# A change to a kernel

A Trainium2 kernel in raw Bass. Each change is traced through the code before it is run; then its result is given, and at the end why.

## The inputs

From the reference program:

~~~python
D_MODEL = 1024
BATCH = 1
SEQ = 256
DEPTH = 1
DILATED_PATTERNS = ((128, 1), (512, 4), (2048, 16))
N_GROUPS = len(DILATED_PATTERNS)
HEADS_PER_GROUP = 4
N_HEADS_A = N_GROUPS * HEADS_PER_GROUP
HEAD_DIM = 128
QKV_WIDTH = N_HEADS_A * HEAD_DIM
ATTN_OUT = HEADS_PER_GROUP * HEAD_DIM
CONV_DIM = D_MODEL
CONV_WIDTH = 31
D_FF = 2816
FFN_CONV_WIDTH = 3
N_BUCKETS = 32
MAX_DISTANCE = 2048
IN_WIDTH = 3 * QKV_WIDTH + 2 * CONV_DIM + 2 * D_MODEL
RMS_EPS = 1e-6
LN_EPS = 1e-5
NEG_INF = -1e30
CHUNK = 64
Q_BLOCK = 128
D_A = D_MODEL // 2
N_A = 64
H_A = D_A // N_A
LORA_W = max(32, int(round(1.8 * D_A ** 0.5 / 32)) * 32)
LORA_A = max(32, int(round(1.8 * D_A ** 0.5 / 32)) * 32)
LORA_G = max(32, int(round(0.6 * D_A ** 0.8 / 32)) * 32)
LNX_EPS = 64e-5
D_B = D_MODEL // 2
HD_B = 64
H_B = D_B // HD_B
D_FF_2 = ((8 * D_MODEL // 3 + 255) // 256) * 256
SHIFT_COLS = 3 * D_A + LORA_W + LORA_A + LORA_G
FOX_COLS = 3 * D_B + H_B
_drawn_inputs = setup_inputs
def setup_inputs(seed=0):
    out = dict(first_inputs(seed))
    for name, value in second_inputs(seed + 1).items():
        if name != "x":
            out[name + "_2"] = value
    return out
def setup_inputs(seed=0):
    import zlib
    import numpy as np
    out = dict(_drawn_inputs(seed))
    spreads = {}
    factors = {'b_gate': 7.942,
     'conv_ln_b': 3.286,
     'ffn_conv_b': 3.199,
     'ffn1_norm_2': 4.361,
     'mix_norm_2': 3.067,
     'rwkv_w_up_2': 8.0,
     'rwkv_a0_2': 8.0,
     'rwkv_k_k_2': 53.776,
     'rwkv_k_a_2': 6.026,
     'rwkv_lnx_g_2': 33.593,
     'rwkv_lnx_b_2': 64.0,
     'fox_f_bias_2': 2.793,
     'fox_q_norm_2': 8.0,
     'fox_k_norm_2': 8.0,
     'ffn2_norm_2': 4.808}
    for name, (base, spread) in spreads.items():
        noise = np.random.default_rng([zlib.crc32(name.encode()), seed]).standard_normal(out[name].shape)
        drawn = base * np.exp(spread * noise) if base else spread * noise
        out[name] = __import__('jax').numpy.asarray(drawn.astype(out[name].dtype))
    for name, factor in factors.items():
        out[name] = (out[name] * factor).astype(out[name].dtype)
    return out
~~~

## The kernel

This version passes the check below. Parts that the changes do not touch are left out, as marked.

~~~python
import math
from contextlib import ExitStack
import numpy as np
import concourse.bass as bass
from concourse import mybir
F32 = mybir.dt.float32
F32R = mybir.dt.float32r
ALU = mybir.AluOpType
ACT = mybir.ActivationFunctionType
AX = mybir.AxisListType
P = 128
T = 256
# ... lines 13 to 62 left out
    def value(self, name):
        return self.count.get(name, 0)
    def one(self, name):
        self.count[name] = self.count.get(name, 0) + 1
        return 1
def block_pair(nc, inp, out, scratch, shifted):
    ctx = ExitStack()
    with ctx:
        S = Signals(nc, ctx)
        def sb(name, shape, dt=F32):
            return ctx.enter_context(nc.sbuf_tensor(name, shape, dt))
        bank = [ctx.enter_context(nc.psum_tensor(f"bank{b}", [P, 512], F32)) for b in range(8)]
# ... lines 75 to 81 left out
        ident, ones, head_ones = sb("ident", [P, P]), sb("ones", [P, P]), sb("head_ones", [P, P])
        par = sb("par", [P, 5 * P])
        eps = sb("eps", [P, 4])
# ... lines 85 to 199 left out
        def gate_source(k, i):
            g, _, _, _ = ffn_sources(k)
            return g.rearrange("a (k p) c -> p (a k) c", p=P)[:, :, bass.ds(i * 256, 256)]
        def val_source(k, i):
            _, v, _, off = ffn_sources(k)
            return v.rearrange("a (k p) c -> p (a k) c", p=P)[:, :, bass.ds(i * 256 + off, 256)]
        def down_source(k, i):
            _, _, d, _ = ffn_sources(k)
# ... lines 208 to 302 left out
        bank_of, reads, times = {}, {}, [0] * 3
        for n in [*range(A_PA), *range(B0, B_RP)]:
            bank_of[n] = n % 3
            times[n % 3] += 1
            reads[n] = times[n % 3]
# ... lines 308 to 341 left out
            g.tensor_copy(head_pick[:, 6:8], head_ones[:, 0:P:HD]).then_inc(S["pool_step"], told.one("pool_step"))
# ... lines 343 to 350 left out
                g.tensor_copy(eye[a:b, :], ident[a:b, a:b]).then_inc(S["pool_step"], told.one("pool_step"))
# ... lines 352 to 663 left out
        def act_mixer(told, act, a, split, spread, state):
# ... lines 665 to 671 left out
            a.activation(small[:, 62:63], ones[:, 0:1], ACT.Tanh)
# ... lines 673 to 702 left out
            a.activation(z, z, ACT.Ln, bias=ones[32:32 + NH, 0:1], scale=1.0).then_inc(
                S["forget_log"], told.one("forget_log"))
            a.activation(small[:, 62:63], ones[:, 0:1], ACT.Sqrt)
            split(B0 + 7)
            act.wait_ge(S["head_sums"], 1)
            a.activation(head_rows, bank[3][0:64, 256:384], ACT.Sqrt, bias=eps[0:64, 3:4], scale=1.0).then_inc(
# ... lines 709 to 747 left out
            for k, (src, e) in enumerate(((fq, 0), (fk, 0), (y_t, 2))):
# ... lines 749 to 756 left out
                a.activation(head_rows, bank[3][0:64, 256:384], ACT.Sqrt, bias=eps[0:64, e:e + 1], scale=1.0 / HD).then_inc(
# ... lines 758 to 802 left out
        def dve_mixer(told, dve, v, split, diagonals, out_bank, state):
# ... lines 804 to 843 left out
            v.tensor_scalar(nabs, z, -1.0, None, ALU.mult).then_inc(S["dve_step"], told.one("dve_step"))
# ... lines 845 to 870 left out
            v.tensor_scalar(z, z, 0.0, None, ALU.min).then_inc(S["dve_step"], told.one("dve_step"))
            dve.wait_ge(S["dve_step"], told.value("dve_step"))
            v.tensor_tensor(nabs, nabs, z, ALU.subtract).then_inc(S["dve_step"], told.one("dve_step"))
            dve.wait_ge(S["dve_step"], told.value("dve_step"))
            v.tensor_tensor_scan(forget[rows_f, :], ones[rows_f, 0:1].to_broadcast([NH, T]), nabs, 0.0, ALU.mult,
# ... lines 876 to 886 left out
            v.tensor_tensor(flat(rate), flat(rate), flat(kk), ALU.mult).then_inc(S["dve_step"], told.one("dve_step"))
# ... lines 888 to 963 left out
                    v.tensor_tensor(state_t, state_t, src, ALU.add).then_inc(S["dve_step"], told.one("dve_step"))
# ... lines 965 to 1074 left out
                        v.tensor_tensor(o, o, pairs(p), ALU.mult).then_inc(S["dve_step"], told.one("dve_step"))
# ... lines 1076 to 1084 left out
                    v.tensor_tensor(gb, gb, pairs(4 + p), ALU.mult).then_inc(S["dve_step"], told.one("dve_step"))
# ... lines 1086 to 1106 left out
        def _(sp):
# ... lines 1108 to 1118 left out
                    sp.dma_start(dst, src).then_inc(S[f"w_landed{slot}"], 16)
            first = raw[0][:, :].rearrange("p (k c) -> p k c", k=NT)
            for q in range(4):
                c = slice(256 * q, 256 * (q + 1))
                sp.dma_start(x[:, :, c], inp["x"].rearrange("a (t p) d -> p (a t) d", p=P)[:, :, c]).then_inc(
                    S[f"x_landed{q}"], 16)
                sp.dma_start(first[:, 2 * q:2 * q + 2, :], chunks[0][0][0][:, 2 * q:2 * q + 2, :]).then_inc(
                    S[FIRST_PARTS[q]], 16)
            second = raw[1][:, :].rearrange("p (k c) -> p k c", k=NT)
            for h in range(2):
                sp.dma_start(second[:, 4 * h:4 * h + 4, :], chunks[1][0][0][:, 4 * h:4 * h + 4, :]).then_inc(
                    S["w_landed1" if h else "w_half_landed"], 16)
            for n in range(2, RING):
                load(n, n % RING, chunks[n])
            sp.wait_ge(S["par_cleared"], 1)
            for at, (group, row, lo, ap) in enumerate(staged[1 + ON_ACT:]):
                if at in (8, 16):
                    n = RING + at // 8 - 1
                    load(n, n % RING, chunks[n])
                n, c = ap.shape
                sp.dma_start(par_in[row:row + n, group, lo:lo + c], ap).then_inc(S["rest_landed"], 16)
            sp.dma_start(heads[0:BUCKETS, 0:GROUPS * HPG], inp["rel_bias"]).then_inc(S["rest_landed"], 16)
            gains = {A_WO: inp["norm_mix_post"][0, :], ffn_at[0] + 12: inp["norm_ffn_post"][0, :],
                     ffn_at[2] + 12: inp["final_norm_2"]}
            for n in range(RING + 2, TOTAL):
                load(n, n % RING, chunks[n])
                if n in gains:
                    gain = gains[n]
                    sp.dma_start(token_gain, bass.AP(gain.tensor, gain.offset, [[0, P], [1, D]])).then_inc(
                        S["gain_landed"], 16)
            for t in range(TT):
                for h in range(2):
                    sp.wait_ge(S["out_low" if h == 0 else "out_high"], t + 1)
                    sp.dma_start(out[0, t * P:(t + 1) * P, 512 * h:512 * (h + 1)],
                                 out_t[:, t, 512 * h:512 * (h + 1)]).then_inc(S["out_stored"], 16)
            sp.wait_ge(S["out_stored"], 16 * 2 * TT)
        runs = bucket_runs()
        UNITS = HPG * TT
        SCALE = HEAD ** -0.5
        def tap(side, i, m, k):
            return par[:, bass.ds(i * 2 + (rows["ffn_conv_w"] + k * 2 * FT + side * FT + m), 1)]
        def tap_bias(side, i, m):
            return par[:, bass.ds(i * 2 + (rows["ffn_conv_b"] + side * FT + m), 1)]
        @block.gpsimd
        def _(pool):
            told = Count()
            g = nc.gpsimd
            def diagonal(v, base, pattern, name=None):
                done = name or "pool_step"
                g.affine_select(out=v, in_=v, compare_op=ALU.not_equal, fill=1.0, base=base,
                                pattern=pattern, channel_multiplier=1).then_inc(S[done], told.one(done))
                pool.wait_ge(S[done], told.value(done))
            g.memset(par_in, 0.0).then_inc(S["par_cleared"], told.one("par_cleared"))
            pool.wait_ge(S["par_cleared"], told.value("par_cleared"))
            g.memset(ident[:], 0.0).then_inc(S["pool_step"], told.one("pool_step"))
            pool.wait_ge(S["pool_step"], told.value("pool_step"))
            diagonal(ident[:], 0, [[-1, P]], "constants")
            g.memset(eps[:, 0:1], 1e-6).then_inc(S["pool_step"], told.one("pool_step"))
# ... lines 1177 to 1184 stand in the diff
            g.memset(table[0:HPG], NEG).then_inc(S["pool_step"], told.one("pool_step"))
            pool.wait_ge(S["pool_step"], told.value("pool_step"))
            exact = BUCKETS // 2
            diagonal(onehot[0:BUCKETS, T - exact:T], 1 - exact, [[1, exact]])
            for b, near, far in runs:
                diagonal(onehot[0:BUCKETS, T - 1 - far:T - near], -b, [[0, far - near + 1]])
            g.memset(head_ones[:], 0.0).then_inc(S["pool_step"], told.one("pool_step"))
            pool.wait_ge(S["pool_step"], told.value("pool_step"))
            g.memset(head_ones[0:HD, 0:HD], 1.0).then_inc(S["pool_step"], told.one("pool_step"))
            pool.wait_ge(S["pool_step"], told.value("pool_step"))
            g.memset(head_ones[HD:P, HD:P], 1.0).then_inc(S["pool_step"], told.one("pool_step"))
            pool.wait_ge(S["pool_step"], told.value("pool_step"))
            g.memset(c_pad[:, :, 0:PAD], 0.0).then_inc(S["constants"], told.one("constants"))
            pool.wait_ge(S["constants"], told.value("constants"))
            def split(n):
                pool.wait_ge(S["w_hi"], n + 1)
                g.tensor_tensor(w_lo[n % RING][:, :], raw[n % RING][:, :], w_hi[n % RING][:, :].bitcast(F32),
                                ALU.subtract).then_inc(S["w_lo_pool"], told.one("w_lo_pool"))
            src = bass.AP(scratch.tensor, scratch.offset + P - 1, [[384, GROUPS * HPG], [-1, P], [1, T]])
            for n in range(3, BY_POOL):
                split(n)
                if n == 7:
                    pool.wait_ge(S["table_ready"], GROUPS)
                    pool.dma_start(scratch.rearrange("g h d -> h g d"), table[0:HPG]).then_inc(S["bias_moved"], 16)
                if n == 9:
                    pool.wait_ge(S["bias_moved"], 16)
                    pool.dma_start(shifted, src).then_inc(S["bias_moved"], 16)
                if n == 12:
                    pool.wait_ge(S["bias_moved"], 32)
                    pool.dma_start(bias_t, shifted.rearrange("h p c -> p h c")).then_inc(S["bias_moved"], 16)
            pool.wait_ge(S["tap_done"], 6 * CONV_W)
            g.tensor_tensor(sq[:, 0, :], flat(conv[:, 0:2, :]), flat(conv[:, 2:4, :]), ALU.add).then_inc(
                S["pool_step"], told.one("pool_step"))
            pool.wait_ge(S["pool_step"], told.value("pool_step"))
            g.tensor_tensor(sq[:, 0, :], sq[:, 0, :], flat(conv[:, 4:6, :]), ALU.add).then_inc(
                S["pool_step"], told.one("pool_step"))
            pool.wait_ge(S["pool_step"], told.value("pool_step"))
            g.tensor_tensor(sq[:, 1, 0:T], sq[:, 0, 0:T], sq[:, 0, T:2 * T], ALU.add).then_inc(
                S["tiles_added"], told.one("tiles_added"))
            second_constants(told, pool, g)
            for p in range(1, 4):
                pool.wait_ge(S["sq_ready"], p + 1)
                if p > 1:
                    pool.wait_ge(S["pool_step"], told.value("pool_step"))
                done = "pool_step" if p < 3 else "tiles_added"
                g.tensor_tensor(sq[:, 0, :], sq[:, 0, :], sq[:, p, :], ALU.add).then_inc(S[done], told.one(done))
            pool.wait_ge(S["scores_read"], GROUPS * UNITS)
            for row, part, ap in ((96, 0, inp["rwkv_w_up_2"]), (0, 1, inp["rwkv_a_up_2"]),
                                  (0, 0, inp["rwkv_g_up_2"])):
                k = ap.shape[1]
                pool.dma_start(lora_w[row:row + k, part, :], ap[0]).then_inc(S["lora_landed"], 16)
            def low_of(n):
                pool.wait_ge(S["w_hi"], n + 1)
                pool.wait_ge(S["w_lo"], n - BY_POOL)
                g.tensor_tensor(w_lo[n % RING][:, :], raw[n % RING][:, :], w_hi[n % RING][:, :].bitcast(F32),
                                ALU.subtract).then_inc(S["w_lo"], told.one("w_lo"))
            low_of(LOW_BY_POOL[0])
# ... lines 1242 to 1267 left out
        def _(act):
# ... lines 1269 to 1276 left out
                if n > 2:
                    act.wait_ge(S["chunk_used"], n - 2)
                a.activation(w_hi[slot][:, :], raw[slot][:, :], ACT.Copy).then_inc(S["w_hi"], told.one("w_hi"))
            def square(p, source):
                if 4 * state["norm"] + p - 3 > 0:
                    act.wait_ge(S["sq_used"], 4 * state["norm"] + p - 3)
                a.activation(sq[:, p, :], source, ACT.Square).then_inc(S["sq_ready"], told.one("sq_ready"))
            def root_mean(t, halves, root, signal):
                half, mean, whole = (stat[:, c + t:c + t + 1] for c in (0, 2, 4))
                for h, (source, ready, count) in enumerate(halves):
                    act.wait_ge(S[ready], count)
                    a.activation(sq[:, h, :], source, ACT.Square, accum_out=half if h == 0 else whole).then_inc(
                        S["half_squared"], told.one("half_squared"))
                    act.wait_ge(S["half_squared"], told.value("half_squared"))
                    if h == 0:
                        a.activation(mean, half, ACT.Identity, bias=eps[:, 0:1], scale=1.0 / D).then_inc(
                            S["act_step"], told.one("act_step"))
                        act.wait_ge(S["act_step"], told.value("act_step"))
                a.activation(root, whole, ACT.Sqrt, bias=mean, scale=1.0 / D).then_inc(S[signal], told.one(signal))
            def tile_ready(last, t, h):
                at = 2 * h + t if last in HALF_FIRST else 2 * t + h
                if at == 3:
                    return "chunk_used", last
                return "tile_summed", 3 * TOKEN_ENDS.index(last) + at + 1
            def token_root(t, ready):
                root_mean(t, [(x[:, t, 512 * h:512 * (h + 1)], *ready(t, h)) for h in range(2)],
                          rcol[:, 2 + t:3 + t], "column")
            def root_table():
                a.activation(small[:, 61:62], ones[:, 0:1], ACT.Sqrt)
            def spread():
                state["spread"] += 1
                act.wait_ge(S["spread"], state["spread"])
                a.activation(rstd[:], bank[3][:, 0:T], ACT.Copy).then_inc(S["rstd"], told.one("rstd"))
                act.wait_ge(S["rstd"], told.value("rstd"))
            def high_part(f, gain, ends):
                act.wait_ge(S["x_turned"], state["upd"] * NT + (f // 4 * 4 + 2 * (f % 2) + 2 if ends else f + 1))
                if ends and f % 4 >= 2:
                    act.wait_ge(S["xg_lo"], state["upd"] * NT + f - 2 + 1)
                a.activation(X_hi[:, f, :], turned_place(f, ends), ACT.Copy, scale=gain_col(gain, f)).then_inc(
                    S["xg_hi"], told.one("xg_hi"))
            def x_scaled(gain, ends, ahead):
                for f in range(NT):
                    high_part(f, gain, ends)
                first = 4 * state["upd"] - 4
                for t in range(TT):
                    token_root(t, lambda t, h: ("x_updated", first + (2 * h + t if ends in HALF_FIRST else 2 * t + h) + 1))
                state["upd"] += 1
                split(ahead)
                spread()
            def post_norm(last):
                if last != A_END:
                    root_table()
                for t in range(TT):
                    root_mean(t, [(bank[4 + 2 * t + h][:, :], *tile_ready(last, t, h)) for h in range(2)],
                              stat[:, 6 + t:7 + t], "post_root")
            act.dma_start(gain_in, inp["norm_mix_pre"][0].rearrange("(r c) -> r c", c=P)).then_inc(S["par_landed"], 16)
            act.wait_ge(S["par_cleared"], 1)
# ... lines 1334 to 1340 stand in the diff
                high_part(2 * q, first_gain, 0)
                act.wait_ge(S[FIRST_PARTS[q]], 16)
                c, name = slice(512 * q, 512 * (q + 1)), "w_hi_first" if q < 3 else "w_hi"
                a.activation(w_hi[0][:, c], raw[0][:, c], ACT.Copy).then_inc(S[name], told.one(name))
                high_part(2 * q + 1, first_gain, 0)
            state["upd"] += 1
            for h in range(2):
                c = slice(1024 * h, 1024 * (h + 1))
                name = "w_hi" if h else "w_hi_first"
                act.wait_ge(S["w_landed1" if h else "w_half_landed"], 16)
                a.activation(w_hi[1][:, c], raw[1][:, c], ACT.Copy).then_inc(S[name], told.one(name))
            for t in range(TT):
                token_root(t, lambda t, h: (f"x_landed{2 * h + 1}", 16))
                split(2 + t)
            spread()
            def feed(k):
                b0, before = ffn_at[k], FPAIRS * state["ffn"]
                state["ffn"] += 1
                def taps(side, i, done):
                    for m in range(2):
                        a.activation(acc[:, side, m, :], u_t[:, side, m * T:m * T + T], ACT.Identity,
                                     bias=tap_bias(side, i, m), scale=tap(side, i, m, 2)).then_inc(
                            S[done], told.one(done))
                def gate_part(i):
                    act.wait_ge(S["gate_read"], before + i + 1)
                    if k == 0:
                        taps(0, i, "taps_gate")
                    else:
                        a.activation(act_t, u_t[:, 0], ACT.Silu).then_inc(S["act_gate"], told.one("act_gate"))
                def val_part(i):
                    if k == 0:
                        act.wait_ge(S["val_read"], before + i + 1)
                        taps(1, i, "taps_val")
                        act.wait_ge(S["conv_gate"], 4 * (i + 1))
                        a.activation(act_t, flat(acc[:, 0]), ACT.Gelu_apprx_tanh).then_inc(
                            S["act_gate"], told.one("act_gate"))
                def f_part(i):
                    act.wait_ge(S["f_ready"], before + i + 1)
                    if i >= 2:
                        act.wait_ge(S["chunk_used"], b0 + 3 * i - 1)
                    a.activation(flat(Y_hi[:, 2 * (i % 2):2 * (i % 2) + 2, :]), f_t, ACT.Copy).then_inc(
                        S["f_hi"], told.one("f_hi"))
                gate_part(0)
                split(b0 + 3)
                val_part(0)
                split(b0 + 4)
                f_part(0)
                gate_part(1)
                split(b0 + 5)
                for i in range(1, FPAIRS - 1):
                    val_part(i)
                    split(b0 + 3 * i + 3)
                    f_part(i)
                    split(b0 + 3 * i + 4)
                    gate_part(i + 1)
                    split(b0 + 3 * i + 5)
                val_part(FPAIRS - 1)
# ... lines 1398 to 1442 left out
            for it in range(UNITS):
# ... lines 1444 to 1452 left out
                if it == 3:
                    act.wait_ge(S["sq_used"], 4 * state["norm"] + 4)
                    a.activation(ln_std, bank[3][:, 0:T], ACT.Sqrt, bias=eps[:, 1:2], scale=1.0 / D).then_inc(
# ... lines 1456 to 1516 left out
        def _(dve):
# ... lines 1518 to 1614 left out
            def feed(k):
# ... lines 1616 to 1619 left out
                    for back in (1, 2):
                        for m in range(2):
                            if back == 2:
                                dve.wait_ge(S[done], told.value(done) - 1)
                            o = acc[:, side, m, back:T]
                            v.scalar_tensor_tensor(out=o, in0=u_t[:, side, m * T:m * T + T - back],
                                                   scalar=tap(side, i, m, 2 - back), in1=o, op0=ALU.mult,
                                                   op1=ALU.add).then_inc(S[done], told.one(done))
                def evacuate(side, i, name):
                    chunk = b0 + side if i == 0 else b0 + 3 * i - 1 + side
                    dve.wait_ge(S["chunk_used"], chunk + 1)
                    dve.wait_ge(S["rstd"], state["rstd"])
                    v.tensor_tensor(u_t[:, side].rearrange("p (m t) -> p m t", m=2), pairs(2 * (i % 2) + side),
                                    over(rstd[:], 2), ALU.mult).then_inc(S[name], told.one(name))
                def gate_part(i, low):
                    evacuate(0, i, "gate_read")
                    split(low)
                    if k == 0:
                        dve.wait_ge(S["gate_read"], told.value("gate_read"))
                        convolve(0, i, "conv_gate", "taps_gate")
                def val_part(i):
                    evacuate(1, i, "val_read")
                def val_conv(i):
                    dve.wait_ge(S["val_read"], told.value("val_read"))
                    if k == 0:
                        convolve(1, i, "conv_val", "taps_val")
                        dve.wait_ge(S["conv_val"], told.value("conv_val"))
                def product(i):
                    dve.wait_ge(S["act_gate"], before + i + 1)
                    v.tensor_tensor(f_t, act_t, flat(acc[:, 1]) if k == 0 else u_t[:, 1], ALU.mult).then_inc(
                        S["f_ready"], told.one("f_ready"))
                def low_part(i):
                    dve.wait_ge(S["f_ready"], told.value("f_ready"))
                    dve.wait_ge(S["f_hi"], before + i + 1)
                    y = slice(2 * (i % 2), 2 * (i % 2) + 2)
                    v.tensor_tensor(flat(Y_lo[:, y, :]), f_t, flat(Y_hi[:, y, :]).bitcast(F32),
                                    ALU.subtract).then_inc(S["f_lo"], told.one("f_lo"))
                gate_part(0, b0 + 2)
                val_part(0)
                split(b0 + 3)
                val_conv(0)
                product(0)
                low_part(0)
                gate_part(1, b0 + 4)
                for i in range(1, FPAIRS - 1):
                    val_part(i)
                    split(b0 + 3 * i + 2)
                    val_conv(i)
                    product(i)
                    split(b0 + 3 * i + 3)
                    low_part(i)
                    gate_part(i + 1, b0 + 3 * i + 4)
                split(b0 + 32)
                val_part(FPAIRS - 1)
                val_conv(FPAIRS - 1)
                product(FPAIRS - 1)
                low_part(FPAIRS - 1)
# ... lines 1677 to 1682 stand in the diff
            def first_low(n, c, name, count):
                dve.wait_ge(S[name], count)
                v.tensor_tensor(w_lo[n][:, c], raw[n][:, c], w_hi[n][:, c].bitcast(F32), ALU.subtract).then_inc(
                    S["w_lo_first"], told.one("w_lo_first"))
            for q in range(4):
                low_part(2 * q, first_gain, 0)
                first_low(0, slice(512 * q, 512 * (q + 1)), *(("w_hi_first", q + 1) if q < 3 else ("w_hi", 1)))
                low_part(2 * q + 1, first_gain, 0)
            for h in range(2):
                first_low(1, slice(1024 * h, 1024 * (h + 1)), *(("w_hi_first", 4), ("w_hi", 2))[h])
            first_low(2, slice(0, 2048), "w_hi", 3)
            state["squared"] += 1
            x_norm()
            def parameters():
                dve.wait_ge(S["par_turned"], 2)
                v.tensor_copy(par[:, 0:P], bank[5][:, T:T + P]).then_inc(S["par_ready"], told.one("par_ready"))
                v.tensor_copy(par[:, P:5 * P], bank[7][:, :]).then_inc(S["par_ready"], told.one("par_ready"))
                dve.wait_ge(S["par_ready"], told.value("par_ready"))
                v.tensor_copy(table[0:HPG, 0, T - 1 - SPAN:T], bank[6][0:HPG, T - 1 - SPAN:T]).then_inc(
                    S["table_ready"], told.one("table_ready"))
                r = DILATION[1]
                v.tensor_copy(table[0:HPG, 1, r - 1:T:r], bank[6][0:HPG, T + r - 1:2 * T:r]).then_inc(
                    S["table_ready"], told.one("table_ready"))
                r = DILATION[2]
                v.tensor_copy(table[0:HPG, 2, r - 1:T:r], bank[5][0:HPG, r - 1:T:r]).then_inc(
                    S["table_ready"], told.one("table_ready"))
            taps_left = [(2 * p + m, k) for p in range(NT // 2) for k in range(CONV_W) for m in range(2)]
            def convolve(count):
                for _ in range(min(count, len(taps_left))):
                    t, k = taps_left.pop(0)
                    src, w = c_pad[:, t, k:k + T], col("conv_dw_w", k * NT + t)
                    part = bank[4 + t // 2][:, t % 2 * T:t % 2 * T + T]
                    if k == 0:
                        v.tensor_scalar(part, src, w, col("conv_dw_b", t), ALU.mult, ALU.add).then_inc(
                            S["tap_done"], told.one("tap_done"))
                    else:
                        dve.wait_ge(S["tap_done"], told.value("tap_done") - 1)
                        v.scalar_tensor_tensor(out=conv[:, t, :] if k == CONV_W - 1 else part, in0=src, scalar=w,
                                               in1=part, op0=ALU.mult, op1=ALU.add).then_inc(
                            S["tap_done"], told.one("tap_done"))
            for n in range(A_GA):
                split(n + 2)
                if n < A_QKV:
                    p = n // 2
                    dst = glu[:, n % 2, p % 2, :]
                    out_bank(n, dst.rearrange("p (m t) -> p m t", m=2))
                    if n % 2:
                        dve.wait_ge(S["glu_sigmoid"], p + 1)
                        v.tensor_tensor(c_pad[:, 2 * p:2 * p + 2, PAD:PAD + T],
                                        glu[:, 0, p % 2, :].rearrange("p (m t) -> p m t", m=2),
                                        glu[:, 1, p % 2, :].rearrange("p (m t) -> p m t", m=2), ALU.mult).then_inc(
                            S["dve_step"], told.one("dve_step"))
                        dve.wait_ge(S["dve_step"], told.value("dve_step"))
                elif n < A_QKV + 12:
                    j = n - A_QKV
                    dst = q_t if j < 6 else k_t
                    out_bank(n, dst[:, 2 * (j % 6):2 * (j % 6) + 2, :])
# ... lines 1740 to 1774 left out
            assert all(t >= 6 for t, _ in taps_left)
# ... lines 1776 to 1830 left out
                    v.tensor_tensor(gc, gc, pairs(p), ALU.mult).then_inc(S["dve_step"], told.one("dve_step"))
# ... lines 1832 to 1878 left out
        def _(pe):
# ... lines 1880 to 1893 left out
            def by_columns(n, slot, b, fresh=None, midway=None, steps=(0, NT)):
# ... lines 1895 to 1897 left out
                for k in range(*steps):
                    if isinstance(n, int) and n == 0:
                        if k in (2, 4):
                            turn_quarter(k // 2 + 1)
                    elif fresh and k == 2:
                        fresh()
                    if fresh:
                        pe.wait_ge(S["xg_hi"], state["xg"] * NT + k + 1)
                    if midway and k == 3:
                        midway()
                    if isinstance(n, int) and n == 0 and k in (2, 4, 6):
                        pe.wait_ge(S["w_lo_first"], k // 2 + 1)
                    if isinstance(n, int) and n == 1 and k == 4:
                        pe.wait_ge(S["w_lo_first"], 6)
                    if fresh:
                        places = [(bank[b][:, m * T:m * T + T], slice(k * 256 + m * P, k * 256 + m * P + P))
                                  for m in range(2)]
                        for m, (o, c) in enumerate(places):
                            pe.matmul(o, w_hi[slot][:, c], hi[:, k, :], start=k == 0 and m == 0, stop=False,
                                      skip_group_check=True)
                            pe.matmul(o, w_lo[slot][:, c], hi[:, k, :], start=False, stop=False,
                                      skip_group_check=True)
                        pe.wait_ge(S["xg_lo"], state["xg"] * NT + k + 1)
                        for o, c in places:
                            mm = pe.matmul(o, w_hi[slot][:, c], lo[:, k, :], start=False, stop=k == NT - 1,
                                           skip_group_check=True)
                        continue
                    for m in range(2):
                        c = k * 256 + m * P
                        mm = three(bank[b][:, m * T:m * T + T], (w_hi[slot][:, c:c + P], w_lo[slot][:, c:c + P]),
                                   (hi[:, k, :], lo[:, k, :]), start=k == 0 and m == 0, stop=k == NT - 1)
                if steps[1] == NT:
                    mm.then_inc(S["chunk_used"], told.one("chunk_used"))
                if fresh:
                    state["xg"] += 1
            def by_tokens(n, slot, b, steps=(0, NT)):
                if steps[0] == 0:
                    split_ready(n)
                for k in range(*steps):
                    wh, wl = (w[slot][:, k * 256:k * 256 + 256] for w in (w_hi, w_lo))
                    for t in range(TT):
                        xh, xl = (h[:, k, t * P:(t + 1) * P] for h in (X_hi, X_lo))
                        mm = three(bank[b][:, t * T:t * T + T], (xh, xl), (wh, wl), start=k == 0 and t == 0,
                                   stop=k == NT - 1)
                if steps[1] == NT:
                    mm.then_inc(S["chunk_used"], told.one("chunk_used"))
            def by_rows(n, slot, first_bank, hi, lo, k0, first, last, final=False, part=None, ends=True):
                steps = part or [(k, o) for k in range(2) for o in range(NT)]
                if part is None or part[0][0] == 0:
                    split_ready(n)
                if final:
                    steps = [(k, 2 * p + m) for p in range(4) for k in range(2) for m in range(2)]
                for at, (k, o) in enumerate(steps):
                    c = k * D + o * P
                    mm = three(bank[first_bank + o // 2][:, o % 2 * T:o % 2 * T + T],
                               (w_hi[slot][:, c:c + P], w_lo[slot][:, c:c + P]), (hi[:, k0 + k, :], lo[:, k0 + k, :]),
                               start=first and k == 0 and o % 2 == 0, stop=last and k == 1)
                    if final and at in (3, 7, 11):
# ... lines 1956 to 1961 stand in the diff
                return [4 * h + f for f in (0, 2, 1, 3)]
            def turn_half(h, ends):
                for f in by_bank(h):
                    for t in range(TT):
                        mm = turn(f, t, ends)
                    mm.then_inc(S["x_turned"], told.one("x_turned"))
            def turn_quarter(q):
                pe.wait_ge(S[f"x_landed{q}"], 16)
                for f in (2 * q, 2 * q + 1):
                    for t in range(TT):
                        mm = turn(f, t, 0)
                    mm.then_inc(S["x_turned"], told.one("x_turned"))
            def turn_early_half(ends):
                pe.wait_ge(S["x_updated"], 4 * TOKEN_ENDS.index(ends) + 2)
                turn_half(0, ends)
            def turn_late_half():
                if state["ends"] in HALF_FIRST:
                    pe.wait_ge(S["x_updated"], 4 * TOKEN_ENDS.index(state["ends"]) + 4)
                    turn_half(1, state["ends"])
                elif state["ends"]:
                    pe.wait_ge(S["x_updated"], 4 * TOKEN_ENDS.index(state["ends"]) + 4)
                    for f in by_bank(1):
                        turn(f, 1, state["ends"]).then_inc(S["x_turned"], told.one("x_turned"))
            def turn_by_tokens(ends):
                before = 4 * TOKEN_ENDS.index(ends)
                for h in range(2):
# ... lines 1988 to 1996 stand in the diff
                tiles = [(t, h) for t in range(TT) for h in range(2)]
                if ends in HALF_FIRST:
                    tiles = [(t, h) for h in range(2) for t in range(TT)]
                steps = [(k, t, h) for k in range(2) for t, h in tiles] if ends is None else [
                    (k, t, h) for t, h in tiles for k in range(2)]
                for at, (k, t, h) in enumerate(steps):
                    o = bank[base + 2 * t + h][:, :]
                    c = k * D + 512 * h
                    yh, yl = (y[:, k0 + k, t * P:(t + 1) * P] for y in (hi, lo))
                    wh, wl = (w[slot][:, c:c + 512] for w in (w_hi, w_lo))
                    last = ends is not None and k == 1
                    pe.matmul(o, yh, wh, start=first and k == 0, stop=False, skip_group_check=True)
                    pe.matmul(o, yl, wh, start=False, stop=False, skip_group_check=True)
                    mm = pe.matmul(o, yh, wl, start=False, stop=last, skip_group_check=True)
                    if last and at < 7:
                        mm.then_inc(S["tile_summed"], told.one("tile_summed"))
                    if ends in HALF_FIRST and at == 5:
                        turn_early_half(ends)
                mm.then_inc(S["chunk_used"], told.one("chunk_used"))
                if ends is not None:
                    state["ends"] = ends
            def spread(copied=True):
                state["diagonals"] += 1
                state["rstd"] += copied
                pe.wait_ge(S["diagonals"], state["diagonals"])
                for t in range(TT):
                    mm = pe.matmul(bank[3][:, t * P:t * P + P], ones[:, :], diag[:, t, :], start=True, stop=True)
                mm.then_inc(S["spread"], told.one("spread"))
            def feed(k):
                b0, before = ffn_at[k], FPAIRS * state["ffn"]
                state["ffn"] += 1
                by_columns(b0, b0 % RING, 0, fresh=turn_late_half)
                by_columns(b0 + 1, (b0 + 1) % RING, 1, midway=spread)
                def body(i, at, parity, first=False):
                    if not first or i == 1:
                        pe.wait_ge(S["gate_read"], i + before)
                    by_columns(at + 2, (b0 + 2) % RING, 2 * (1 - parity))
                    if first and i == 0:
                        pe.wait_ge(S["rstd"], state["rstd"])
                    else:
                        pe.wait_ge(S["val_read"], i + before)
                    by_columns(at + 3, b0 % RING, 2 * (1 - parity) + 1)
                    pe.wait_ge(S["f_lo"], i + (before + 1))
                    rows_to_tokens(at + 4, (b0 + 1) % RING, (Y_hi, Y_lo), 2 * parity, first and i == 0)
                body(0, b0, 0, first=True)
                body(1, b0 + 3, 1, first=True)
                with pe.Fori(1, (FPAIRS - 1) // 2) as h:
                    for parity in range(2):
# ... lines 2045 to 2055 stand in the diff
                if reads[n] - 1 > 0:
                    pe.wait_ge(S[f"bank{b}_read"], reads[n] - 1)
                if n < A_QKV + 12:
                    by_columns(n, n % RING, b, fresh=turn_late_half if n == 0 else None, midway=spread if n == 2 else None)
# ... lines 2060 to 2066 stand in the diff
                        pe.transpose(bank[7][:, (group - 1) * P:group * P], par_in[:, group, :], ident[:])
                    for g in range(GROUPS):
                        mm = pe.matmul(bank[6 - g // 2][0:HPG, g % 2 * T:g % 2 * T + T],
                                       heads[0:BUCKETS, g * HPG:g * HPG + HPG], onehot[0:BUCKETS, :], start=True,
                                       stop=True)
                    mm.then_inc(S["par_turned"], told.one("par_turned"))
            def scores(it):
                j, i = divmod(it, TT)
                if it == 0:
                    pe.wait_ge(S["tap_done"], 4 * CONV_W)
                    for b, r in enumerate(all_read(A_QKV + 12)):
                        pe.wait_ge(S[f"bank{b}_read"], r)
                else:
                    pe.wait_ge(S["scores_read"], GROUPS * it)
                for gr in range(GROUPS):
                    h = gr * HPG + j
                    mm = pe.matmul(bank[4 + gr // 2][:, gr % 2 * T:gr % 2 * T + P * (i + 1)],
                                   q_t[:, h, i * P:(i + 1) * P], k_t[:, h, 0:P * (i + 1)], start=True, stop=True)
                mm.then_inc(S["scores"], told.one("scores"))
            last_gate = bank_of[A_GA + 7]
            free_first = [3] + [b for b in range(3) if b != last_gate] + [last_gate]
            tiles = [2 * b + m for b in free_first for m in range(2)]
            scores(0)
            for it in range(UNITS):
                n = A_GA + it
                j, i = divmod(it, TT)
                pe.wait_ge(S[f"bank{bank_of[n]}_read"], reads[n] - 1)
                by_columns(n, n % RING, bank_of[n])
                if it == 0:
                    pe.wait_ge(S["tap_done"], 6 * CONV_W)
                else:
                    pe.wait_ge(S["attn_lo"], it)
                pe.wait_ge(S["probs"], it + 1)
                nb = GROUPS * (i + 1)
                for b in range(nb):
                    mm = pe.transpose(bank[6 + b // 4][:, b % 4 * P:b % 4 * P + P],
                                      s_t[:, it % 2, b * P:(b + 1) * P], ident[:])
                mm.then_inc(S["probs_turned"], told.one("probs_turned"))
                if it + 1 < UNITS:
                    scores(it + 1)
                else:
                    for b in free_first[1:3]:
                        pe.wait_ge(S[f"bank{b}_read"], all_read(A_PA)[b])
                    pe.wait_ge(S["silu_lo"], 1)
                    by_rows(A_PA, A_PA % RING, 0, Y_hi, Y_lo, 4, True, False, part=[(0, o) for o in tiles[:6]],
                            ends=False)
                if it == 0:
                    pe.wait_ge(S["tiles_added"], 1)
                    pe.matmul(bank[3][:, 0:T], ones[:, :], sq[:, 1, 0:T], start=True, stop=False)
                    pe.wait_ge(S["tap_done"], NT * CONV_W)
                    for t in range(6, NT):
                        mm = pe.matmul(bank[3][:, 0:T], ones[:, :], conv[:, t, :], start=False, stop=t == NT - 1)
                    mm.then_inc(S["mean_summed"], told.one("mean_summed"))
                    for b, r in enumerate(all_read(A_GA)):
                        pe.wait_ge(S[f"bank{b}_read"], r)
                if it == 2:
                    pe.wait_ge(S["centred"], 1)
                    pe.wait_ge(S["tiles_added"], 2)
                    for h in range(2):
                        for m in range(2):
                            c = slice(m * T + h * P, m * T + (h + 1) * P)
                            pe.matmul(bank[3][:, h * P:(h + 1) * P], ones[:, :], sq[:, 0, c], start=m == 0,
# ... lines 2129 to 2187 left out
~~~

## The check

Each version is built for the chip and then run in the instruction-level simulator with its race detector on. The run must end, and the outputs must be finite and agree with the reference within bounds. A version can fail by a data race, a semaphore race, a deadlock, NaN or inf, wrong values, a read of memory that it has not written, or a refusal by the build. The simulator fills memory that was never written with NaN and refuses most reads of bytes that still belong to an earlier tile.

## Change 1, to the kernel above

~~~diff
--- before.py
+++ after.py
@@ -1177,8 +1177,7 @@
             g.memset(eps[:, 1:2], 1e-5).then_inc(S["pool_step"], told.one("pool_step"))
             g.memset(eps[:, 2:3], 64e-5).then_inc(S["pool_step"], told.one("pool_step"))
             g.memset(eps[:, 3:4], 0.0).then_inc(S["pool_step"], told.one("pool_step"))
-            g.memset(ones[:], 1.0).then_inc(S["constants"], told.one("constants"))
-            pool.wait_ge(S["constants"], told.value("constants"))
+            pool.wait_ge(S["dve_step"], 1)
             pool.wait_ge(S["pool_step"], told.value("pool_step"))
             g.memset(onehot[0:BUCKETS, :], 0.0).then_inc(S["pool_step"], told.one("pool_step"))
             pool.wait_ge(S["pool_step"], told.value("pool_step"))
@@ -1334,7 +1333,7 @@
             for group, row, lo, ap in staged[1:1 + ON_ACT]:
                 n, c = ap.shape
                 act.dma_start(par_in[row:row + n, group, lo:lo + c], ap).then_inc(S["rest_landed"], 16)
-            act.wait_ge(S["constants"], 2)
+            act.wait_ge(S["dve_step"], 1)
             root_table()
             act.wait_ge(S["par_ready"], 1)
             for q in range(4):
@@ -1677,6 +1676,7 @@
                 split(b0 + 33)
                 if k > 0:
                     split(b0 + 34)
+            v.memset(ones[:], 1.0).then_inc(S["dve_step"], told.one("dve_step"))
             dve.wait_ge(S["par_turned"], 1)
             v.tensor_copy(first_gain, bank[0][:, 0:NT]).then_inc(S["par_ready"], told.one("par_ready"))
             dve.wait_ge(S["par_ready"], told.value("par_ready"))
@@ -1956,6 +1956,9 @@
                         mm.then_inc(S["pair_summed"], 1)
                 if ends:
                     mm.then_inc(S["chunk_used"], told.one("chunk_used"))
+            def stay_awake(times, unused):
+                for _ in range(times):
+                    pe.matmul(unused[:, T:T + P], ones[:, :], ones[:, :], start=True, stop=True)
             def turn(f, t, ends):
                 return pe.transpose(turned_place(f, ends)[:, t * P:(t + 1) * P], x[:, t, f * P:(f + 1) * P], ident[:])
             def by_bank(h):
@@ -1988,9 +1991,11 @@
                     pe.wait_ge(S["x_updated"], before + h + 1)
                     for f in by_bank(h):
                         turn(f, 0, ends)
+                    stay_awake(3 - h, bank[1])
                 pe.wait_ge(S["x_updated"], before + 3)
                 for f in by_bank(0):
                     turn(f, 1, ends).then_inc(S["x_turned"], told.one("x_turned"))
+                stay_awake(2, bank[1])
             def rows_to_tokens(n, slot, both, k0, first, ends=None, base=4):
                 split_ready(n)
                 hi, lo = both
@@ -2045,11 +2050,15 @@
                         body(h * 2 + parity, h * 6 + (b0 + 3 * parity), parity)
                 pe.wait_ge(S["f_lo"], before + FPAIRS)
                 rows_to_tokens(b0 + 32, (b0 + 32) % RING, (Y_hi, Y_lo), 0, False, ends=(ffn_at[1], B0, TOTAL)[k])
+            pe.wait_ge(S["dve_step"], 1)
+            stay_awake(4, bank[7])
             pe.wait_ge(S["constants"], 1)
             pe.wait_ge(S["par_landed"], 16)
             pe.transpose(bank[0][:, 0:NT], gain_in, ident[0:NT, 0:NT]).then_inc(S["par_turned"], told.one("par_turned"))
-            for q in range(2):
-                turn_quarter(q)
+            stay_awake(2, bank[7])
+            turn_quarter(0)
+            stay_awake(6, bank[7])
+            turn_quarter(1)
             pe.wait_ge(S["par_ready"], 1)
             for n in range(A_GA):
                 b = bank_of[n]
@@ -2060,7 +2069,7 @@
                 else:
                     by_tokens(n, n % RING, b)
                 if n == 2:
-                    pe.wait_ge(S["constants"], 3)
+                    pe.wait_ge(S["constants"], 2)
                     pe.wait_ge(S["rest_landed"], 16 * len(staged))
                     pe.transpose(bank[5][:, T:T + P], par_in[:, 0, :], ident[:])
                     for group in range(1, 5):
~~~

### Trace

1. Hunks in order.
   - Pool: the `ones` memset with its `constants` increment and wait goes; `pool.wait_ge(S["dve_step"], 1)` comes.
   - ACT: `wait_ge(S["constants"], 2)` becomes `wait_ge(S["dve_step"], 1)` before `root_table()`.
   - DVE: `v.memset(ones[:], 1.0)` increments `dve_step`.
   - PE: new helper `stay_awake`, fp32 matmuls of `ones` by `ones` into columns 256:384 of a bank.
   - `turn_by_tokens`: 3, 2 and 2 such matmuls into `bank[1]`.
   - PE start: wait `dve_step` 1, then 4, 2 and 6 matmuls into `bank[7]` around the gain transpose and the first two quarters.
   - PE at n == 2: `constants` threshold 3 becomes 2.

2. Counts of `constants`. Formerly `diagonal(ident[:], 0, ..., "constants")` gave 1, `ones` gave 2 and `c_pad` gave 3. Now ident gives 1 and `c_pad` gives 2. Pool's own wait uses `told.value("constants")`, which is 2. PE's `wait_ge(S["constants"], 2)` at n == 2 still means the pad is cleared. No printed line waits for 3 any longer, so the printed thresholds can all be reached.

3. Counts of `dve_step`. The memset is at the head of the DVE main stream, before `dve.wait_ge(S["par_turned"], 1)`, and has no wait in front of it in the printed lines. It uses `told.one("dve_step")`, so later waits by `told.value` shift by one with it. The first printed later increment is the `c_pad` product at n == 1, value 2, if hidden helpers add none. Value 1 can come only from the engine's first increment. Three consumers wait for 1: Pool, ACT and PE. None of these closes a cycle, because the memset depends on nobody.

4. Who reads `ones`, and after what? ACT's `root_table()` reads `ones[:, 0:1]` after `dve_step` 1. PE's `stay_awake(4, bank[7])` stands behind the same wait, as do `spread` and the later sums. Pool waits too. DVE itself reads `ones` in the scan, after waits on far larger `dve_step` values. The move of the write to `ones` is closed.

5. Operands of `stay_awake`: stationary `[128,128]` fp32, moving `[128,128]` fp32, output 128 fp32 columns of one bank. This is legal, since the Trainium skill's PSUM page limits a matmul to one bank. `start=True` clears the written bits of the whole bank in all four quadrants, so a group open in that bank would lose its sum. At the start no accumulation has begun. In `turn_by_tokens`, the last pair has i = 10, and `pairs(2 * 0 + 1)` is bank 1. PE has waited for `f_lo` of all pairs before the last `rows_to_tokens`, which follows the val read of bank 1. That closes the FFN val use. Transposed pieces in bank 1 or bank 7 depend on `turned_place`, which is left out; this stays undecided.

6. What else did the removed waits carry? The old Pool order was:
   - `diagonal(ident[:], ...)`, `constants` = 1;
   - `g.memset(eps[:, 0:1], 1e-6)`, then columns 1, 2 and 3, each on `pool_step`;
   - `g.memset(ones[:], 1.0)`, `constants` = 2.

   ACT waited for `constants` 2, an increment on a Pool memset issued after all four `eps` writes. That wait therefore also placed the `eps` writes ahead of ACT. The new wait names a DVE memset, which follows no Pool instruction at all. Is there another edge from the `eps` writes to ACT's first read of `eps`?

7. The first read of `eps`. After the first two chunks ACT runs `token_root(0, ...)`, so `root_mean` issues Square for h = 0, waits on `half_squared`, then runs `a.activation(mean, half, ACT.Identity, bias=eps[:, 0:1], ...)`. The waits of ACT up to there are:
   - `par_cleared` 1, Pool's first memset, before `eps`;
   - `dve_step` 1, from DVE, after nothing of Pool's;
   - `par_ready` 1, from DVE after `par_turned` 1, which PE raises after `constants` 1 and `par_landed`;
   - `x_turned` 1 to 8, from PE;
   - the `FIRST_PARTS`, `w_half_landed`, `w_landed1` and `x_landed1` DMA semaphores, loads issued by SP;
   - its own `half_squared`.

8. Can PE or DVE pass an edge on indirectly? PE's turns 0 to 3 follow `constants` 1 and `x_landed`. Turns 4 to 7 occur in `by_columns(0, ...)` at k = 2 and 4, behind `xg_hi`, `xg_lo` and `w_lo_first`, signals of ACT and DVE. `split_ready(0)` is hidden, but chunk 0's low part is made by DVE's `first_low`. The Pool split loop starts at n = 3. PE's wait for `constants` 2 comes only at n == 2, and those matmuls need `rstd`, which itself needs this root. The only Pool edge reaching ACT is thus `constants` 1, raised by the ident diagonal, before the `eps` memset is issued. Nothing printed orders the write of `eps[:, 0:1]` before the read.

9. Does timing rescue it? The memset is small, and ACT waits long for DMAs and turns, so its value is very probably there; wrong numbers or NaN are unlikely. The engines are ordered only by semaphores, as the Trainium skill's overview says, so the pair is unordered all the same. For t = 1 the same column is read again after `split(2)`, which is chunk work outside Pool's share.

10. Neighbouring reads of `eps`: column 1 at it == 3 and columns 2 and 3 in the mixer come long after, when PE has waited for `constants` 2 and its results have reached ACT. Only column 0 in the first norm is exposed.

11. Ranking. The `eps[:, 0:1]` write by Pool against ACT's bias read lacks an order on every schedule and is met early. The bank 1 and bank 7 warm-up writes are a second, undecided PSUM risk of the same class. Deadlock does not appear in the printed lines. The forecast is a data race reported on `eps`; a hidden wait on Pool's progress would be the main way for the version to pass.

Verdict before the run: it fails with a data race (chance of passing: 15 in 100).

### Result

The version failed with a data race.

~~~text
RaceCondition: Single-core race (core 0)
READ(eps) without proper synchronization with prior op WRITE(eps) which is Pool instruction #9, but this READ is only synchronized with Pool instructions through #8.
Prior Instruction I-457 :  PL Memset wait:S[constants]>=1 out=[dt.float32@eps_set:[[4, 128], [1, 1]]] mode=Const constant=897988541  update:S[pool_step]++1
Current Instruction I-760 : ACT Activation wait:S[half_squared]>=1 out=[dt.float32@stat_set+2:[[18, 128], [1, 1]]] in=[dt.float32@stat_set:[[18, 128], [1, 1]], dt.float32@eps_set:[[4, 128], [1, 1]], 0.0009765625, 0] func=ActivationFunctionType.Identity  update:S[act_step]++1
~~~

## Trying a fix

Steps 6 to 8 found this fault. Pool instruction #9, I-457, is the `eps[:, 0:1]` memset; I-760 is ACT's Identity in `root_mean`, ordered only through Pool #8, the ident diagonal. ACT needs its own edge from the `eps` writes.

~~~diff
--- before.py
+++ after.py
@@ -1335,4 +1335,5 @@
                 act.dma_start(par_in[row:row + n, group, lo:lo + c], ap).then_inc(S["rest_landed"], 16)
             act.wait_ge(S["dve_step"], 1)
+            act.wait_ge(S["pool_step"], 5)
             root_table()
             act.wait_ge(S["par_ready"], 1)
~~~

The ident memset makes `pool_step` 1 and the four `eps` memsets make it 5, so ACT passes only after all of them. Pool itself waits for 5 before its next `pool_step` increment, so that one is ordered after the counted ones. No cycle appears: those memsets need only Pool's own earlier steps. The remaining risk is a later fault in the warm-up writes to `bank[1]` or `bank[7]`, whose neighbours depend on the left-out `turned_place`. Chance of passing: 80 in 100.

The patched version passed the check.

The run confirms that the added `pool_step` wait closes the race and that the warm-up matmuls in `bank[1]` and `bank[7]` hide no second fault the check can see; the patched version was not run on a chip. The patch cures the fault and keeps all of change 1. The wait stands earlier than it must: it precedes `root_table()`, although ACT's first read of `eps` comes later.

## Why change 1 failed

The deciding rule, from the Trainium skill's architecture overview, is that engines run in parallel and synchronize only through semaphores. Before the change, ACT's wait for `constants` 2 was met by a Pool memset issued after the `eps` memsets, so it covered them as well as `ones`. A chip is exposed too: a late memset would leave a wrong bias. The DMA and turn waits make that improbable (not run).

The trace in hindsight. The forecast was right. Step 6 found the lost ordering, and steps 7 and 8 ruled out another path.

Step 8 is false in "those matmuls need `rstd`". At n == 2 the printed dependency before PE's `constants` wait is `midway=spread`, which waits for `diagonals`; ACT writes `rstd` only after that spread. The conclusion stands, taking `diagonals` to follow the root, whose lines are left out. Step 8 is also false in calling `constants` 1 the only Pool edge that reaches ACT: `par_cleared` 1, listed in step 7, is another, but it too comes before the `eps` memsets.

Step 5 left `turned_place` open. The patched version keeps every `stay_awake` call in banks 1 and 7 and passes, so the simulator finds no fault there. Steps 3 and 8 also leaned on hidden helpers, and the message confirms that none supplied the missing Pool edge.

To carry over. When an initialisation moves to another engine and a wait is retargeted to it, list every earlier access on the old engine that the old threshold also covered, and check that each still has an edge to every later conflicting access that relied on that wait.
